# A change to a kernel

A Trainium2 kernel in Tile for eight cores. Each change is traced through the code before it is run; then its result is given, and at the end why.

## The inputs

From the reference program:

~~~python
D_MODEL = 1024
BATCH = 1
SEQ = 512
DEPTH = 2
GRID_W = 64
CTX_LEN = 256
N_RET_HEADS = 4
RET_HEAD_DIM = 128
N_GLA_HEADS = 4
GLA_KEY_DIM = 64
GLA_VAL_DIM = 128
GLA_GATE_RANK = 16
GLA_GATE_NORM = 16.0
D_FF = 4 * D_MODEL
CHUNK = 64
ROPE_BASE = 10000.0
LN2 = 0.6931471805599453
EPS = 1e-6
RET_W = N_RET_HEADS * RET_HEAD_DIM
GLA_K = N_GLA_HEADS * GLA_KEY_DIM
GLA_V = N_GLA_HEADS * GLA_VAL_DIM
MIX_W = RET_W + GLA_V
IN_SPLITS = (RET_W, RET_W, RET_W, RET_W, GLA_K, GLA_K, GLA_V, GLA_V, GLA_GATE_RANK, GLA_GATE_RANK)
IN_W = 4 * RET_W + 2 * GLA_K + 2 * GLA_V + 2 * GLA_GATE_RANK
kernel_name = 'hybrid_retention_gla_dit_block'
_drawn_inputs = setup_float32
def setup_float32(seed: int = 0) -> dict:
    key = jax.random.key(0)
    ks = jax.random.split(key, 17)
    f32 = jnp.float32
    def nrm(k, shape, s):
        return jax.random.normal(k, shape, f32) * s
    heads = jnp.arange(N_RET_HEADS, dtype=f32)
    base = jnp.stack([-(5.0 + heads) * LN2, -(5.5 + heads) * LN2], axis=0)
    ret_decay = base[None] + nrm(ks[8], (DEPTH, 2, N_RET_HEADS), 0.01)
    return {
        'x': nrm(ks[0], (BATCH, SEQ, D_MODEL), 1.0),
        'c': nrm(ks[1], (BATCH, D_MODEL), 1.0),
        'ctx': nrm(ks[2], (BATCH, CTX_LEN, D_MODEL), 1.0),
        'c_ctx': nrm(ks[3], (D_MODEL,), 1.0),
        'ada_w': nrm(ks[4], (DEPTH, D_MODEL, 6 * D_MODEL), 0.5 * D_MODEL ** -0.5),
        'ada_b': nrm(ks[5], (DEPTH, 6 * D_MODEL), 0.02),
        'norm1_g': 1.0 + nrm(ks[6], (DEPTH, D_MODEL), 0.02),
        'w_in': nrm(ks[7], (DEPTH, D_MODEL, IN_W), D_MODEL ** -0.5),
        'ret_decay': ret_decay,
        'gla_gate_up': nrm(ks[9], (DEPTH, 2, GLA_GATE_RANK, GLA_K), GLA_GATE_RANK ** -0.5),
        'gla_gate_b': nrm(ks[10], (DEPTH, 2, GLA_K), 0.1),
        'gla_norm_g': 1.0 + nrm(ks[11], (DEPTH, GLA_VAL_DIM), 0.02),
        'w_out': nrm(ks[12], (DEPTH, MIX_W, D_MODEL), MIX_W ** -0.5),
        'norm2_g': 1.0 + nrm(ks[13], (DEPTH, D_MODEL), 0.02),
        'w_mlp1': nrm(ks[14], (DEPTH, D_MODEL, D_FF), D_MODEL ** -0.5),
        'w_mlp2': nrm(ks[15], (DEPTH, D_FF, D_MODEL), D_FF ** -0.5),
        'final_g': 1.0 + nrm(ks[16], (D_MODEL,), 0.02),
    }
def setup_float32(seed=0):
    import zlib
    import numpy as np
    out = dict(_drawn_inputs(seed))
    spreads = {}
    factors = {'norm1_g': 5.214,
     'gla_gate_b': 6.107,
     'gla_norm_g': 8.0,
     'norm2_g': 4.362,
     'final_g': 2.843}
    for name, (base, spread) in spreads.items():
        noise = np.random.default_rng([zlib.crc32(name.encode()), seed]).standard_normal(out[name].shape)
        drawn = base * np.exp(spread * noise) if base else spread * noise
        out[name] = jnp.asarray(drawn.astype(out[name].dtype))
    for name, factor in factors.items():
        out[name] = (out[name] * factor).astype(out[name].dtype)
    return out
def setup_inputs():
    return {k: jnp.asarray(v).astype(jnp.bfloat16) for k, v in setup_float32(0).items()}
~~~

## The kernel

This version passes the check below. Parts that the changes do not touch are left out, as marked.

~~~python
import contextlib
import numpy as np
import ml_dtypes
import concourse.bass as bass
from concourse import mybir
ALL8 = ("core_a", "core_b", "hbm")
GROUPS = [list(range(8))]
BF = mybir.dt.bfloat16
F32 = mybir.dt.float32
ACT = mybir.ActivationFunctionType
ALU = mybir.AluOpType
EPS = 1e-6
# ... lines 13 to 22 left out
def _tables():
# ... lines 24 to 33 left out
    mc = np.stack([p <= 63, p > 63, p >= 64, p < 64], 1).astype(float)
    consts = np.concatenate([ident, perm, lf, lb, ones, mc], 1).astype(bf)
    m1 = np.stack([s <= t, s > t], 1)
    mask = np.stack([m1, m1], 1).reshape(128, 512).astype(np.int16)
    rope = np.zeros((2, 128, 2, 512), np.float64)
# ... lines 39 to 45 left out
    rope = rope.astype(bf)
# ... lines 47 to 60 left out
def kernel(tc, ins, outs):
# ... lines 62 to 65 left out
    mask_d = nc.inline_tensor(mask_np, name="maskd")
    rope_d = nc.inline_tensor(rope_np, name="roped")
# ... lines 68 to 74 left out
    kind = within(nc.sync, pid >> 2, 1)
    def after(inst, *anchors):
        for a in anchors:
            if a is not None:
                tc.add_manual_dep(inst.ins, a.ins.name, mybir.DependencyInfo(mybir.DependencyClass.Sync, mybir.DependencyReason.DATA), reason="paced load")
        return inst
    with contextlib.ExitStack() as es:
        P1 = es.enter_context(tc.sbuf_pool(name="per", bufs=1))
        WK = es.enter_context(tc.sbuf_pool(name="wk", bufs=2))
        PS = es.enter_context(tc.psum_pool(name="ps", bufs=1))
        def half(dt=F32, n=512):
            return PS.tile([128, n], dt, name="ps", tag="ps", bufs=6)
        def full():
            return half()
        def longer():
            return PS.tile([128, 512], F32, name="lg", tag="lg", bufs=2)
        dma = nc.sync.dma_start
# ... lines 92 to 100 left out
        dma(out=craw[:, 0:1], in_=ins["c"][0, :].rearrange("(p o) -> p o", o=1))
        dma(out=craw[:, 1:2], in_=ins["c_ctx"][:].rearrange("(p o) -> p o", o=1))
        adma(out=cst[:], in_=consts_d[:, :])
        dma(out=xrow[64:96, :], in_=ins["ctx"][0, :, :])
        pdma(out=rows[0:16, :], in_=ins["norm1_g"].rearrange("l (j p) -> (l j) p", p=128))
        dma(out=xrow[0:32, :], in_=ins["x"][0, bass.ds(pid * 32, 32), :])
        pdma(out=abrow[:], in_=ins["ada_b"].rearrange("l (j p) -> (l j) p", p=128))
        dma(out=xrow[32:64, :], in_=ins["x"][0, bass.ds(pid * 32 + 256, 32), :])
# ... lines 109 to 114 left out
        qs, ks, kb, cA, cB, isgla, isret = (pc[:, i:i + 1] for i in range(7))
# ... lines 116 to 118 left out
        rope = P1.tile([128, 2, 512], BF, name="rope")
        mask = P1.tile([128, 512], mybir.dt.int16, name="mask")
# ... lines 121 to 125 left out
        for l in range(2):
            w_in.append(P1.tile([128, 8, 512], BF, name=f"win{l}"))
            w_o.append(P1.tile([128, 8, 1024], BF, name=f"wo{l}", tag="wo"))
            w_1.append(P1.tile([128, 8, 512], BF, name=f"w1{l}"))
            w_2.append(P1.tile([128, 4, 1024], BF, name=f"w2{l}"))
        recent = []
        def paced(*anchors, **kw):
            i = after(dma(**kw), *anchors, recent[-2] if len(recent) > 1 else None)
            recent.append(i)
            return i
        def load_win(l, blocks, *anchors):
            src = ins["w_in"][l].rearrange("(j p) c -> p j c", p=128)
            for b in blocks:
                n = 64 if b == 1 else 128
                paced(*anchors, out=w_in[l][:, :, b * 128:b * 128 + n], in_=src[:, :, bass.ds(offs[b], n)])
                if b == 1:
                    paced(out=w_in[l][:, :, 192:256], in_=src[:, :, bass.ds(offd, 64)])
        def load_wo(l, *anchors):
            src = ins["w_out"][l].rearrange("(h p) d -> p h d", p=128)
            for i in range(4):
                paced(*anchors, out=w_o[l][:, i * 2:i * 2 + 2, :], in_=src[:, i * 2:i * 2 + 2, :])
        def load_mlp(l, *anchors):
            s1 = ins["w_mlp1"][l].rearrange("(j p) c -> p j c", p=128)
            s2 = ins["w_mlp2"][l].rearrange("(j p) c -> p j c", p=128)
            for i in range(2):
                paced(*anchors, out=w_1[l][:, i * 4:i * 4 + 4, :], in_=s1[:, i * 4:i * 4 + 4, :])
            for i in range(2):
                paced(*anchors, out=w_2[l][:, i * 2:i * 2 + 2, :], in_=s2[:, i * 2:i * 2 + 2, :])
        def load_ada(l, b0, b1, *anchors):
            for c0 in range(b0, b1, 2048):
                paced(*anchors, out=adaw[l][:, c0:c0 + 2048], in_=ins["ada_w"][l, :, c0:c0 + 2048])
        wsrc0 = ins["w_in"][0].rearrange("(j p) c -> p j c", p=128)
        dma(out=w_in[0][:, :, 128:192], in_=wsrc0[:, :, bass.ds(offs[1], 64)])
        dma(out=w_in[0][:, :, 192:256], in_=wsrc0[:, :, bass.ds(offd, 64)])
# ... lines 160 to 179 left out
        mod = [P1.tile([128, 6, 8, 2], F32, name=f"mod{l}") for l in range(2)]
# ... lines 181 to 187 left out
        def ada_send(l, b0, b1):
            n = b1 - b0
            ps = half()
# ... lines 191 to 193 left out
            parts_done.append(nc.vector.tensor_copy(part[:], ps[:, 0:n * 2]))
            allp = P1.tile([128, 8, n * 2], F32, name=f"ma{l}{b0}", tag="adaall", bufs=2)
            allgather(allp[:], part[:], "ada")
            return l, b0, b1, allp
        def ada_sum_pool(l, b0, b1, allp):
            n = b1 - b0
            for k in (4, 2):
                nc.gpsimd.tensor_tensor(allp[:, 0:k, :], allp[:, 0:k, :], allp[:, k:2 * k, :], op=ALU.add)
            mf = mod[l][:].rearrange("p m j s -> p (m j s)")[:, b0 * 2:b1 * 2]
            nc.gpsimd.tensor_tensor(mf, allp[:, 0, :], allp[:, 1, :], op=ALU.add)
            m2 = mod[l][:].rearrange("p m j s -> p (m j) s")[:, b0:b1, :]
            nc.gpsimd.tensor_tensor(m2, m2, adab[:, l * 48 + b0:l * 48 + b1].unsqueeze(2).broadcast_to([128, n, 2]), op=ALU.add)
        def ada_sum(l, b0, b1, allp):
            n = b1 - b0
            mf = mod[l][:].rearrange("p m j s -> p (m j s)")[:, b0 * 2:b1 * 2]
            nc.vector.tensor_reduce(mf, allp[:].rearrange("p r f -> p f r"), axis=mybir.AxisListType.X, op=ALU.add)
            m2 = mod[l][:].rearrange("p m j s -> p (m j) s")[:, b0:b1, :]
            nc.vector.tensor_tensor(m2, m2, adab[:, l * 48 + b0:l * 48 + b1].unsqueeze(2).broadcast_to([128, n, 2]), op=ALU.add)
        S = [[P1.tile([128, 8, 2], F32, name=f"S{l}{w}") for w in range(2)] for l in range(2)]
        def mkS(l, w):
# ... lines 214 to 220 stand in the diff
        N0 = [2, 4, 0]
        x = [P1.tile([128, 8, 32], F32, name=f"x{g}") for g in range(3)]
        es.enter_context(tc.manual_schedule(engines={mybir.EngineType.PE, mybir.EngineType.SP}))
        ada00 = ada_send(0, 0, 16)
        after(dma(out=w_in[0][:, :, 0:128], in_=wsrc0[:, :, bass.ds(offs[0], 128)]), parts_done[0])
        dma(out=pc[:], in_=pc_d[bass.ds(pid, 1), :, :].rearrange("o p f -> (o p) f"))
        dma(out=up[96:112, :, 0:64], in_=ins["gla_gate_up"][:, 0, :, bass.ds(head * 64, 64)].rearrange("l r f -> r l f"))
        dma(out=up[112:128, :, 64:128], in_=ins["gla_gate_up"][:, 1, :, bass.ds(head * 64, 64)].rearrange("l r f -> r l f"))
        dma(out=up[64:65, :, :].rearrange("p l (d f) -> p (l d) f", d=2), in_=ins["gla_gate_b"][:, :, bass.ds(head * 64, 64)].rearrange("l d f -> (l d) f").unsqueeze(0))
        dma(out=rd[:], in_=ins["ret_decay"][:, :, bass.ds(head, 1)].rearrange("l d o -> (l d o)").partition_broadcast(128))
        dma(out=rows[16:32, :], in_=ins["norm2_g"].rearrange("l (j p) -> (l j) p", p=128))
        dma(out=rows[32:40, :], in_=ins["final_g"].rearrange("(j p) -> j p", p=128))
        dma(out=rows[40:42, :], in_=ins["gla_norm_g"][:, :])
        transposed_cols(cols[:, 0:16], rows[0:16, :], 16)
        transposed_cols(adab[:], abrow[:], 96)
        ada_sum(*ada00)
        s_ready = mkS(0, 0)
# ... lines 238 to 240 left out
        for g in (C, A, B):
# ... lines 242 to 253 left out
        hs_ins = {}
        def norm_gather(l, w, g):
# ... lines 256 to 259 left out
            h1 = WK.tile([128, 8, 32], F32, name="h1")
# ... lines 261 to 268 left out
        def scale_gather(l, g):
# ... lines 270 to 290 left out
            nc.scalar.activation(r2[:], ln[:], ACT.Exp, scale=-1.0)
            grs = WK.tile([128, 8, 32], F32, name="grs")
            nc.gpsimd.tensor_tensor(grs[:], mod[l][:, 5, :, st:st + 1].broadcast_to([128, 8, 32]), r2[:].unsqueeze(1).broadcast_to([128, 8, 32]), op=ALU.mult)
            grs_of[g] = grs
            return hT
        def centre_values(l, k):
            wv = w_in[l][:, k * 2:k * 2 + 2, 256:384]
            m = WK.tile([128, 2], F32, name="wvm")
            nc.vector.tensor_reduce(m[:], wv, axis=mybir.AxisListType.X, op=ALU.add)
            nc.vector.tensor_scalar(m[:], m[:], isret, 1.0 / 128, op0=ALU.mult, op1=ALU.mult)
            nc.vector.tensor_tensor(wv, wv, m[:].unsqueeze(2).broadcast_to([128, 2, 128]), op=ALU.subtract)
        class Mix:
            def __init__(self, l, g, hT, ms):
                self.l, self.g, self.hT, self.ms = l, g, hT, ms
                self.need_o = not (l == 1 and g == C)
            def qk(self, parts=(1, 0)):
                w, hT = w_in[self.l], self.hT
                if parts[0] == 1:
                    self.qkr = WK.tile([128, 2, 256], BF, name="qkr", bufs=3)
                    self.anchor = None
                for a in parts:
                    if a == 0 and not self.need_o:
                        continue
                    ps = half()
# ... lines 315 to 326 stand in the diff
                z = half()
                for ch in range(2):
                    nc.tensor.matmul(z[:, ch * 128:(ch + 1) * 128], lhsT=self.qkr[64:128, 1, ch * 128:(ch + 1) * 128], rhs=upz[64:128, self.l, :], start=True, stop=True)
                self.z = z
                ll = self.ll = WK.tile([128, 256], F32, name="ll")
                nc.scalar.activation(ll[:], z[:, 0:256], ACT.Abs)
                nc.scalar.activation(ll[:], ll[:], ACT.Exp, scale=-1.0)
                nc.scalar.activation(ll[:], ll[:], ACT.Ln, bias=1.0)
                if not later:
                    self.log_gate()
            def log_gate(self):
                z, ll = self.z, self.ll
                self.la = WK.tile([128, 2, 2, 64], BF, name="la")
                nc.vector.scalar_tensor_tensor(self.la[:].rearrange("p c d f -> p (c d f)"), z[:, 0:256], 0.0, ll[:], op0=ALU.min, op1=ALU.subtract)
            def vproj(self, later=False):
                w, hT = w_in[self.l], self.hT
                ps = self.vps = half()
                for ch in range(2):
                    for j in range(8):
                        nc.tensor.matmul(ps[:, ch * 128:(ch + 1) * 128], lhsT=hT[:, j, ch * 128:(ch + 1) * 128], rhs=w[:, j, 256:384], start=j == 0, stop=j == 7)
# ... lines 347 to 358 stand in the diff
                self.gc = WK.tile([128, 2, 128], F32, name="gc", bufs=2)
                nc.vector.tensor_scalar(self.gc[:], self.gps[:, 0:256].rearrange("p (c f) -> p c f", c=2), -40.0, None, op0=ALU.max)
            def gate_exp(self):
                self.sg = WK.tile([128, 2, 128], F32, name="sg", tag="sg", bufs=3)
                nc.scalar.activation(self.sg[:], self.gc[:], ACT.Exp, scale=-1.0)
            def gate_ln(self):
                nc.scalar.activation(self.sg[:], self.sg[:], ACT.Ln, bias=1.0)
            def gate_exp2(self):
                nc.scalar.activation(self.sg[:], self.sg[:], ACT.Exp, scale=-1.0)
            def gate_mul(self, eng=None):
                (eng or nc.gpsimd).tensor_tensor(self.sg[:], self.sg[:], self.gc[:], op=ALU.mult)
            def gate_act(self):
                self.gate_clamp()
                self.gate_exp()
                self.gate_ln()
                self.gate_exp2()
                self.gate_mul()
            def rope(self):
                if self.g == C:
                    self.qkx = self.qkr
                    return
                self.rope_mm()
                self.rope_t1(nc.gpsimd if self.l == 0 and self.g == A else nc.vector)
                self.rope_t2()
            def rope_mm(self):
                pr = self.pr = full()
                nc.tensor.matmul(pr[:], lhsT=perm, rhs=self.qkr[:].rearrange("p a t -> p (a t)"), start=True, stop=True)
            def rope_t1(self, eng):
                o = self.g * 256
                self.t1 = WK.tile([128, 2, 256], BF, name="t1")
                eng.tensor_tensor(self.t1[:], self.qkr[:], rope[:, 0:1, o:o + 256].broadcast_to([128, 2, 256]), op=ALU.mult)
            def rope_t2(self):
                o = self.g * 256
                t2 = WK.tile([128, 2, 256], BF, name="t2")
                nc.vector.tensor_tensor(t2[:], self.pr[:].rearrange("p (a t) -> p a t", a=2), rope[:, 1:2, o:o + 256].broadcast_to([128, 2, 256]), op=ALU.mult)
                self.qkx = WK.tile([128, 2, 256], BF, name="qkx")
                nc.vector.tensor_tensor(self.qkx[:], self.t1[:], t2[:], op=ALU.add)
            def decay(self):
                self.cum_mm()
                self.decay_k()
                self.decay_ms()
# ... lines 400 to 408 stand in the diff
                            lt = self.la[:, ch, d, :]
                            nc.tensor.matmul(c4[h * 64:h * 64 + 64, d, ch, :], lhsT=lt, rhs=Lm[d], start=True, stop=True)
                            nc.tensor.matmul(m4[h * 64:h * 64 + 64, d, ch, :], lhsT=lt, rhs=mcol[d], start=True, stop=True)
            def decay_k(self):
                Ek = WK.tile([128, 2, 256], BF, name="Ek")
                for d in range(2):
                    i = self.l * 2 + d
                    nc.scalar.activation(Ek[:, d, :], self.cum[:, d * 256:(d + 1) * 256], ACT.Exp, scale=nesc[:, i:i + 1])
                self.kd = WK.tile([128, 2, 256], BF, name="kd", tag="kd", bufs=3)
                nc.vector.tensor_tensor(self.kd[:], self.qkx[:, 1:2, :].broadcast_to([128, 2, 256]), Ek[:], op=ALU.mult)
            def decay_ms(self):
                ms, xm = self.ms
                n0 = N0[self.g]
                for d in range(2):
                    i = self.l * 2 + d
                    nc.scalar.activation(ms[:, d, n0:n0 + 2, :], self.m4[:, d, :, :], ACT.Exp, scale=esc[:, i:i + 1])
                for d, n, k, nx in {C: [(0, 0, 1, 1), (1, 1, 1, 0)], A: [(0, 1, 2, 2), (1, 3, 1, 2)], B: [(1, 0, 1, 5), (0, 3, 2, 4), (1, 4, 2, 3)]}[self.g]:
                    nc.gpsimd.tensor_tensor(xm[:, d, n:n + k], ms[:, d, n:n + k, 1], ms[:, d, nx:nx + k, 0], op=ALU.mult)
            def decay_q(self):
                self.decay_eq()
                self.decay_qd()
            def decay_eq(self):
                self.Eq = WK.tile([128, 2, 256], BF, name="Eq")
                for d in range(2):
                    i = self.l * 2 + d
                    nc.scalar.activation(self.Eq[:, d, :], self.cum[:, d * 256:(d + 1) * 256], ACT.Exp, scale=esc[:, i:i + 1])
            def decay_qd(self):
                self.qd = WK.tile([128, 2, 256], BF, name="qd", tag="qd", bufs=3)
                eng = nc.gpsimd if self.l == 0 and self.g != B else nc.vector
                eng.tensor_tensor(self.qd[:], self.qkx[:, 0:1, :].broadcast_to([128, 2, 256]), self.Eq[:], op=ALU.mult)
            def kT(self):
                ktp = half(BF, 512)
                for i in range(4):
                    nc.tensor.transpose(ktp[:, i * 128:(i + 1) * 128], self.kd[:, i // 2, (i % 2) * 128:(i % 2 + 1) * 128], ident)
                self.kt = WK.tile([128, 4, 128], BF, name="kt")
                nc.vector.tensor_copy(self.kt[:].rearrange("p a f -> p (a f)"), ktp[:])
            def kv_(self):
# ... lines 446 to 456 left out
            def mask_half(self, ch):
                v = slice(ch * 256, ch * 256 + 256)
                nc.vector.copy_predicated(am[self.g][:, v], mask[:, v], self.scp[:, v])
            def scores(self, behind=None, halves=False):
                scp = self.scp = full()
                for i in range(4):
                    ch, d = i // 2, i % 2
# ... lines 464 to 470 left out
        class Scan:
# ... lines 472 to 476 left out
            def step(self, d, i, eng=None):
                self.e(d, i)
                self.s(d, i, eng)
# ... lines 480 to 499 left out
        class Out:
# ... lines 501 to 511 left out
            def post(self):
# ... lines 513 to 520 left out
        def stats(o):
# ... lines 522 to 533 left out
            o.rstd = WK.tile([128, 2], F32, name="rstd")
# ... lines 535 to 538 left out
        def gated(o):
            o.y = WK.tile([128, 2, 128], BF, name="y", bufs=3)
            for c in range(2):
                nc.vector.scalar_tensor_tensor(o.y[:, c, :], o.cols[c], o.mup[:, c:c + 1], o.m.sg[:, c, :], op0=ALU.subtract, op1=ALU.mult)
        def stats_centred(o):
            o.cols = [o.op[:, c * 128:(c + 1) * 128] for c in range(2)]
            for c in range(2):
                junk = WK.tile([128, 128], BF, name="junk")
                nc.scalar.activation(junk[:], o.cols[c], ACT.Square, scale=128 ** -0.5, accum_out=o.rstd[:, c:c + 1])
        def rstd_act(r):
            nc.scalar.activation(r, r, ACT.Ln, bias=epsb)
            nc.scalar.activation(r, r, ACT.Exp, scale=-0.5)
        def gated_centred(o):
            o.y = WK.tile([128, 2, 128], BF, name="y", bufs=3)
            nc.vector.tensor_tensor(o.y[:].rearrange("p c f -> p (c f)"), o.op[:, 0:256], o.m.sg[:].rearrange("p c f -> p (c f)"), op=ALU.mult)
        def diag(o, eng=None):
            o.dg = WK.tile([128, 2, 128], BF, name="dg", bufs=3)
            if eng is None:
                nc.scalar.activation(o.dg[:, 0, :], ident, ACT.Copy, scale=o.rstd[:, 0:1])
            else:
                eng.tensor_scalar(o.dg[:, 0, :], ident, o.rstd[:, 0:1], None, op0=ALU.mult)
            nc.vector.tensor_scalar(o.dg[:, 1, :], ident, o.rstd[:, 1:2], None, op0=ALU.mult)
        def warm(n):
            ps = half()
            for _ in range(n):
                nc.tensor.matmul(ps[:], lhsT=ident, rhs=cst[:, 0:512], start=True, stop=True)
        def gated_add(ps3, g, gate, j0=0, per_token=None):
            n = ps3.shape[1]
            tmp = WK.tile([128, n, 32], F32, name="gt", tag=f"gt{n}")
            gv = per_token[:, j0:j0 + n, :] if per_token is not None else gate[:, j0:j0 + n, ST[g]:ST[g] + 1].broadcast_to([128, n, 32])
            nc.vector.tensor_tensor(tmp[:], ps3, gv, op=ALU.mult)
            nc.vector.tensor_tensor(x[g][:, j0:j0 + n, :], x[g][:, j0:j0 + n, :], tmp[:], op=ALU.add)
        def y_send(l, ysrc, groups, stream):
            n = 32 * len(groups)
# ... lines 573 to 590 stand in the diff
            return sb
        def shift_bias(l, sb):
            ps = half()
            for f in range(4):
                for j in range(8):
                    nc.tensor.matmul(ps[:, f * 2:f * 2 + 2], lhsT=w_1[l][:, j, f * 128:(f + 1) * 128], rhs=sb[:, j, :], start=j == 0, stop=j == 7)
# ... lines 597 to 601 left out
        class Mlp:
            def __init__(self, l, g, hT, bias=None):
                self.l, self.g, self.hT, self.bias = l, g, hT, bias
                self.irs, self.grs = (irs_of[g], grs_of[g]) if bias is not None else (None, None)
                self.hid = WK.tile([128, 4, 256], BF, name="hid")
                self.msrc = None
                self.squares = []
            def up_(self, f2):
                for f in (f2 * 2, f2 * 2 + 1):
                    ps = half()
# ... lines 612 to 614 left out
                    if self.bias is not None:
# ... lines 616 to 626 left out
            def down(self, j2):
# ... lines 628 to 644 left out
            def send(self):
                self.mdst = [WK.tile([128, 8, 128], BF, name="mdst", tag=f"mdst{h}", bufs=2) for h in range(2)]
                with tc.collective(replica_groups=GROUPS, shared_outs=[m[:] for m in self.mdst], sems=2, stream=f"r{self.g}") as cc:
                    incs = []
                    for h in range(2):
                        src = self.msrc[h][:].rearrange("p s j t -> p s (j t)")
                        incs.append(cc.remote_dma_broadcast_einops(self.mdst[h][:], src, remote_sem=cc.sems[h], rearrange="R p S f -> S p R f"))
# ... lines 652 to 657 left out
            def sum(self):
                for h in range(2):
                    ps = half()
                    for r in range(8):
                        nc.tensor.matmul(ps[:, 0:128], lhsT=ident, rhs=self.mdst[h][:, r, :], start=r == 0, stop=r == 7)
                    gated_add(ps[:, 0:128].rearrange("p (j t) -> p j t", j=4), self.g, mod[self.l][:, 5, :, :], h * 4, self.grs)
        class Final:
# ... lines 665 to 676 left out
            def turn(self):
# ... lines 678 to 680 left out
                tp = half(BF, 512)
# ... lines 682 to 684 left out
                nc.scalar.activation(rs[:], sums[:, 0:1], ACT.Ln, bias=epsb)
                nc.scalar.activation(rs[:], rs[:], ACT.Exp, scale=-0.5)
                self.os_ = WK.tile([128, 256], BF, name="os", bufs=2)
                nc.vector.tensor_scalar(self.os_[:], tp[:, 0:256], rs[:], None, op0=ALU.mult)
            def store(self):
# ... lines 690 to 692 left out
                if g == A:
# ... lines 694 to 697 left out
                for h, eng in enumerate((nc.sync, nc.scalar)):
                    p = slice(h * 64, h * 64 + 64)
                    allgather(og[p], self.os_[p], f"h{g}{h}")
                for h, eng in enumerate((nc.sync, nc.scalar)):
                    p = slice(h * 64, h * 64 + 64)
                    eng.dma_start(out=dst[p], in_=og[p])
# ... lines 704 to 709 stand in the diff
        upz = P1.tile([128, 2, 128], BF, name="upz")
        gn = P1.tile([128, 2], F32, name="gn")
        lg0 = P1.tile([128, 4], F32, name="lg0")
        lg = P1.tile([128, 4], F32, name="lg")
        esc = P1.tile([128, 4], F32, name="esc")
        nesc = P1.tile([128, 4], F32, name="nesc")
        with tc.issue_after(hs_ins[B].ins):
            nc.vector.tensor_copy(cols[:, 16:42], cps[:, 16:42])
            nc.vector.tensor_scalar(upz[:], up[:], isgla, None, op0=ALU.mult)
            nc.vector.tensor_scalar(gn[:], cols[:, 40:42], isgla, isret, op0=ALU.mult, op1=ALU.add)
        with tc.issue_after(rs_ins[B].ins):
            nc.scalar.activation(lg0[:], rd[:], ACT.Exp)
            nc.scalar.activation(lg[:], lg0[:], ACT.Ln, scale=-1.0, bias=1.0)
        with tc.issue_after(hs_ins[B].ins):
            nc.vector.tensor_scalar(esc[:], lg[:], cA, cB, op0=ALU.mult, op1=ALU.add)
            nc.vector.tensor_scalar(nesc[:], esc[:], -1.0, None, op0=ALU.mult)
        am = [P1.tile([128, 512], BF, name=f"am{g}") for g in range(3)]
        for g in range(3):
            nc.gpsimd.memset(am[g][:], 0.0)
        yc = P1.tile([128, 8, 32], BF, name="yc")
        y0 = P1.tile([128, 8, 64], BF, name="y0")
        ms0 = [P1.tile([128, 2, 6, 2], F32, name="ms0"), P1.tile([128, 2, 6], F32, name="xm0")]
        m0 = {g: Mix(0, g, h0[g], ms0) for g in (C, A, B)}
# ... lines 733 to 892 stand in the diff
            scan1.s(1, 0)
            scan1.s(0, 1, pool)
            scan1.s(0, 2, pool)
            b_.qk((0,))
            a_.gate_exp()
            b_.cum_mm()
            b_.rope_mm()
            b_.rope_t1(nc.vector)
            b_.gate_clamp()
            b_.rope_t2()
            b_.decay_k()
            b_.decay_ms()
            a_.gate_ln()
            b_.vproj()
            a_.scores()
            b_.gate_exp()
            b_.decay_eq()
            b_.kT()
            b_.gate_ln()
            scan1.s(0, 3, pool)
            a_.gate_exp2()
            b_.gate_exp2()
            a_.gate_mul()
            b_.decay_qd()
            b_.kv_()
            scan1.s(1, 1)
            scan1.step(1, 2)
            scan1.step(0, 4, pool)
            b_.gate_mul()
            b_.scores(halves=True)
            b_.mask_half(1)
            scan1.step(1, 3)
            b_.mask_half(0)
            scan1.step(1, 4)
            ob.o(1)
            oa.o(1)
            rstd = WK.tile([128, 4], F32, name="rstd4")
            for k, o in enumerate((ob, oa)):
                o.rstd = rstd[:, k * 2:k * 2 + 2]
                stats_centred(o)
                gated_centred(o)
            rstd_act(rstd[:])
            bps = shift_bias(1, sb1)
            diag(ob)
            diag(oa, nc.gpsimd)
            ob.post()
            oa.post()
            bf1 = shift_evac(1, bps)
# ... lines 941 to 947 stand in the diff
        h2[B] = scale_gather(1, B)
        ma, mb = Mlp(1, A, h2[A], bf1), Mlp(1, B, h2[B], bf1)
        fa, fb = Final(A), Final(B)
        ma.up_(0)
        ma.up_(1)
        mb.up_(0)
        for j2 in range(4):
            ma.down(j2)
        mb.up_(1)
        ma.sum()
        mb.down(0)
        mb.down(1)
        fa.norm()
        fa.turn()
        mb.down(2)
        mb.down(3)
        mb.sum()
# ... lines 965 to 968 left out
~~~

## The check

Each version is built for the chip and then run in the instruction-level simulator with its race detector on. The run must end, and the outputs must be finite and agree with the reference within bounds. A version can fail by a data race, a semaphore race, a deadlock, NaN or inf, wrong values, a read of memory that it has not written, or a refusal by the build. The simulator fills memory that was never written with NaN and refuses most reads of bytes that still belong to an earlier tile. Tile gives a tile its slot at its first write; tiles of one tag take their slots in the order in which the code first writes them, while other ready work may be reordered; a deadlock over slots is found when the kernel is built.

## Change 1, to the kernel above

~~~diff
--- before.py
+++ after.py
@@ -214,7 +214,7 @@
             m = mod[l][:, 1 + 3 * w, :, :]
             g = cols[:, w * 16 + l * 8:w * 16 + l * 8 + 8].unsqueeze(2).broadcast_to([128, 8, 2])
             return nc.vector.scalar_tensor_tensor(S[l][w][:], m, 1.0, g, op0=ALU.add, op1=ALU.mult)
-        VEC = {mybir.EngineType.DVE, mybir.EngineType.Activation, mybir.EngineType.Pool}
+        VEC = {mybir.EngineType.DVE, mybir.EngineType.Activation}
         A, B, C = 0, 1, 2
         ST = [0, 0, 1]
         GO = [0, 32, 64]
@@ -315,12 +315,10 @@
                     for j in range(8):
                         i = nc.tensor.matmul(ps[:, 0:256], lhsT=w[:, j, a * 128:(a + 1) * 128], rhs=hT[:, j, :], start=j == 0, stop=j == 7)
                         self.anchor = self.anchor or i
-                    if a == 1 and (self.g == B or self.l == 1 and self.g == A):
+                    if a == 1 and self.g != C:
                         nc.vector.tensor_scalar(self.qkr[:, 1, :], ps[:, 0:256], ks, kb, op0=ALU.mult, op1=ALU.add)
                     elif a == 1:
                         nc.scalar.activation(self.qkr[:, 1, :], ps[:, 0:256], ACT.Identity, scale=ks, bias=kb)
-                    elif self.g == B and self.l == 0:
-                        nc.scalar.activation(self.qkr[:, 0, :], ps[:, 0:256], ACT.Copy, scale=qs)
                     else:
                         nc.vector.tensor_scalar(self.qkr[:, 0, :], ps[:, 0:256], qs, None, op0=ALU.mult)
             def gates(self, later=False):
@@ -347,12 +345,25 @@
                 if not later:
                     self.v_evac()
             def v_evac(self):
+                if self.l == 0:
+                    self.v_mean()
+                self.v_out()
+            def v_mean(self):
+                m = self.vm = WK.tile([128, 2], F32, name="vm")
+                nc.vector.tensor_reduce(m[:], self.vps[:, 0:256].rearrange("p (c f) -> p c f", c=2), axis=mybir.AxisListType.X, op=ALU.add)
+                nc.vector.tensor_scalar(m[:], m[:], isret, -1.0 / 128, op0=ALU.mult, op1=ALU.mult)
+            def v_out(self):
                 self.v = WK.tile([128, 2, 128], BF, name="v", tag="v", bufs=4)
-                nc.scalar.activation(self.v[:].rearrange("p c f -> p (c f)"), self.vps[:, 0:256], ACT.Copy)
-            def gproj(self):
+                if self.l == 1:
+                    nc.scalar.activation(self.v[:].rearrange("p c f -> p (c f)"), self.vps[:, 0:256], ACT.Copy)
+                    return
+                for c in range(2):
+                    nc.scalar.activation(self.v[:, c, :], self.vps[:, c * 128:(c + 1) * 128], ACT.Identity, bias=self.vm[:, c:c + 1])
+            def gproj(self, chunks=(0, 1)):
                 w, hT = w_in[self.l], self.hT
-                self.gps = longer()
-                for ch in range(2):
+                if chunks[0] == 0:
+                    self.gps = longer()
+                for ch in chunks:
                     for j in range(8):
                         nc.tensor.matmul(self.gps[:, ch * 128:(ch + 1) * 128], lhsT=hT[:, j, ch * 128:(ch + 1) * 128], rhs=w[:, j, 384:512], start=j == 0, stop=j == 7)
             def gate_clamp(self):
@@ -400,9 +411,9 @@
                 if self.need_o:
                     self.decay_q()
             def cum_mm(self):
-                cum = self.cum = full()
+                cum = self.cum = longer()
                 c4 = cum[:].rearrange("p (d c t) -> p d c t", d=2, c=2)
-                m4 = self.m4 = half()[:, 0:8].rearrange("p (d c k) -> p d c k", d=2, c=2)
+                m4 = self.m4 = self.z[:, 256:264].rearrange("p (d c k) -> p d c k", d=2, c=2)
                 for d in range(2):
                     for ch in range(2):
                         for h in range(2):
@@ -573,18 +584,15 @@
             yall = P1.tile([128, 8, n], BF, name=f"yall{l}{n}")
             alltoall(yall[:], ysrc[:], stream)
             return yall
-        def w_out_stage(l, yall, g, k=0, later=False):
-            adds = []
-            for h in range(2):
+        def w_out_stage(l, yall, g, k=0, halves=(0, 1)):
+            for h in halves:
                 ps = half()
                 for jj in range(4):
                     j = h * 4 + jj
                     for r in range(8):
                         i = nc.tensor.matmul(ps[:, jj * 32:(jj + 1) * 32], lhsT=w_o[l][:, r, j * 128:(j + 1) * 128], rhs=yall[:, r, k * 32:(k + 1) * 32], start=r == 0, stop=r == 7)
-                adds.append((ps[:, 0:128].rearrange("p (j t) -> p j t", j=4), g, mod[l][:, 2, :, :], h * 4))
-                if not later:
-                    gated_add(*adds[-1])
-            return (lambda: [gated_add(*a) for a in adds]) if later else i
+                gated_add(ps[:, 0:128].rearrange("p (j t) -> p j t", j=4), g, mod[l][:, 2, :, :], h * 4)
+            return i
         def shift_cols(l):
             sb = P1.tile([128, 8, 2], BF, name=f"sb{l}")
             nc.vector.tensor_copy(sb[:], mod[l][:, 3, :, :])
@@ -704,6 +712,8 @@
         h0 = {g: norm_gather(0, 0, g) for g in (C, A, B)}
         for b in (2, 3):
             after(dma(out=w_in[0][:, :, b * 128:(b + 1) * 128], in_=wsrc0[:, :, bass.ds(offs[b], 128)]), hs_ins[C])
+            if b == 2:
+                after(dma(out=rope[:], in_=rope_d[bass.ds(kind, 1), :, :, :].rearrange("o p a t -> (o p) a t")), hs_ins[C])
         warm(8)
         cps = half(BF, 512)
         nc.tensor.transpose(cps[:, 0:42], rows[0:42, :], ident[0:42, 0:42])
@@ -733,160 +743,219 @@
         c_, a_, b_ = m0[C], m0[A], m0[B]
         scan0 = Scan(ms0, m0)
         pool = nc.gpsimd
-        c_.qk()
-        paced(c_.anchor, out=rope[:], in_=rope_d[bass.ds(kind, 1), :, :, :].rearrange("o p a t -> (o p) a t"))
-        paced(c_.anchor, out=mask[:], in_=mask_d[:, :])
-        load_ada(0, 2048, 6144)
-        load_wo(0)
-        load_mlp(0)
-        load_ada(1, 0, 6144)
-        load_win(1, [1, 0, 2, 3])
-        c_.gates()
-        c_.rope()
-        a_.qk()
-        a_.gates()
-        c_.decay()
-        c_.vproj()
-        a_.rope()
-        c_.kT()
-        c_.gproj()
-        c_.kv_()
-        a_.decay()
-        c_.scores()
-        scan0.step(0, 0); scan0.step(1, 0)
-        c_.gate_act()
-        a_.vproj()
-        oc = Out(0, c_, scan0, yc, 0)
-        b_.qk()
-        b_.gates()
-        oc.o()
-        stats(oc)
-        gated(oc)
-        diag(oc)
-        ada01 = ada_send(0, 16, 48)
-        a_.kT()
-        scan0.step(0, 1, pool)
-        b_.rope()
-        b_.vproj()
-        a_.kv_()
-        scan0.step(0, 2, pool)
-        b_.decay()
-        a_.scores()
-        b_.gproj()
-        oc.post()
-        yallc = y_send(0, yc, [C], "yc")
-        ada_sum_pool(*ada01)
-        mkS(0, 1)
-        scan0.step(1, 1); scan0.step(0, 3, pool)
-        with tc.high_priority(300):
+        oa, ob, oc = Out(0, a_, scan0, y0, 0), Out(0, b_, scan0, y0, 32), Out(0, c_, scan0, yc, 0)
+        with tc.manual_schedule(engines=VEC):
+            c_.qk()
+            paced(c_.anchor, out=mask[:], in_=mask_d[:, :])
+            load_ada(0, 2048, 6144)
+            load_wo(0)
+            load_mlp(0)
+            load_ada(1, 0, 6144)
+            load_win(1, [1, 0, 2, 3])
+            c_.gates(later=True)
+            a_.qk((1,))
+            c_.log_gate()
+            a_.qk((0,))
+            a_.rope_t1(pool)
+            c_.cum_mm()
+            c_.rope()
+            c_.decay_k()
+            a_.gates(later=True)
+            a_.rope_mm()
+            c_.vproj(later=True)
+            c_.decay_ms()
+            c_.decay_eq()
+            c_.decay_qd()
+            a_.rope_t2()
+            a_.log_gate()
+            b_.qk((1,))
+            c_.kT()
+            c_.v_mean()
+            a_.cum_mm()
+            a_.decay_k()
+            b_.gates(later=True)
+            b_.qk((0,))
+            b_.rope_t1(pool)
+            c_.v_out()
+            a_.vproj(later=True)
+            b_.log_gate()
+            a_.v_mean()
+            b_.rope_mm()
+            b_.cum_mm()
+            b_.rope_t2()
+            a_.decay_eq()
+            a_.decay_qd()
+            a_.kT()
+            b_.decay_k()
+            a_.v_out()
+            a_.decay_ms()
+            b_.decay_ms()
+            b_.vproj(later=True)
+            b_.v_mean()
             b_.kT()
+            b_.v_out()
+            c_.kv_()
+            a_.kv_()
+            a_.gproj((0,))
+            b_.decay_eq()
+            scan0.e(0, 0)
+            scan0.e(1, 0)
+            scan0.e(0, 1)
+            scan0.e(1, 1)
+            scan0.e(0, 2)
+            scan0.e(0, 3)
+            scan0.s(0, 3, pool)
+            scan0.s(0, 1, pool)
+            scan0.s(0, 2, pool)
             b_.kv_()
-            scan0.step(1, 2); scan0.step(0, 4, pool)
-        with tc.high_priority(300):
-            b_.gate_act()
-            b_.scores(scan0.last)
-            scan0.step(1, 3); scan0.step(1, 4)
-        a_.gproj()
-        a_.gate_act()
-        oa, ob = Out(0, a_, scan0, y0, 0), Out(0, b_, scan0, y0, 32)
-        ob.o(1)
-        with tc.high_priority(600):
-            stats(ob)
+            a_.gproj((1,))
+            a_.gate_clamp()
+            b_.decay_qd()
+            scan0.s(1, 1)
+            a_.gate_exp()
+            scan0.step(1, 2)
+            scan0.step(1, 3)
+            scan0.step(0, 4, pool)
+            scan0.step(1, 4)
+            a_.scores(halves=True)
+            b_.gproj()
+            b_.scores(halves=True)
+            b_.gate_clamp()
+            a_.gate_ln()
+            b_.mask_half(1)
+            b_.gate_exp()
+            b_.mask_half(0)
+            a_.gate_exp2()
+            b_.gate_ln()
+            a_.mask_half(1)
+            a_.mask_half(0)
+            a_.gate_mul()
+            b_.gate_exp2()
+            b_.gate_mul(nc.vector)
+            ada01 = ada_send(0, 16, 48)
+            ob.o(1)
             oa.o(1)
-            stats(oa)
-            gated(ob)
-            gated(oa)
+            c_.gproj()
+            rstd = WK.tile([128, 4], F32, name="rstd4")
+            for k, o in enumerate((ob, oa)):
+                o.rstd = rstd[:, k * 2:k * 2 + 2]
+            stats_centred(ob)
+            gated_centred(ob)
+            stats_centred(oa)
+            gated_centred(oa)
+            rstd_act(rstd[:])
+            c_.scores(halves=True)
             diag(ob)
-            diag(oa)
-        add_c = w_out_stage(0, yallc, C, later=True)
-        with tc.high_priority(600):
+            diag(oa, nc.gpsimd)
+            c_.gate_clamp()
             ob.post()
             oa.post()
             yall = y_send(0, y0, [A, B], "y")
-        add_c()
-        h2 = {C: norm_gather(0, 1, C)}
-        w_out_stage(0, yall, A)
-        mc = Mlp(0, C, h2[C])
-        last = w_out_stage(0, yall, B, 1)
-        h2[A] = norm_gather(0, 1, A)
-        mc.up_(0)
+            scan0.s(0, 0)
+            scan0.s(1, 0)
+            c_.gate_exp()
+            c_.mask_half(0)
+            c_.mask_half(1)
+            c_.gate_ln()
+            c_.gate_exp2()
+            ada_sum(*ada01)
+            mkS(0, 1)
+            oc.o()
+            c_.gate_mul(nc.vector)
+            oc.rstd = WK.tile([128, 2], F32, name="rstd2")[:]
+            stats_centred(oc)
+            gated_centred(oc)
+            rstd_act(oc.rstd)
+            diag(oc)
+            warm(3)
+            w_out_stage(0, yall, A)
+            oc.post()
+        yallc = y_send(0, yc, [C], "yc")
+        w_out_stage(0, yall, B, 1, halves=(0,))
+        h2 = {A: norm_gather(0, 1, A)}
+        w_out_stage(0, yall, B, 1, halves=(1,))
+        w_out_stage(0, yallc, C, halves=(0,))
         h2[B] = norm_gather(0, 1, B)
-        mc.up_(1)
+        last = w_out_stage(0, yallc, C, halves=(1,))
+        ma = Mlp(0, A, h2[A])
+        ma.up_(0)
+        h2[C] = norm_gather(0, 1, C)
+        ma.up_(1)
         for j2 in range(4):
-            mc.down(j2)
+            ma.down(j2)
         load_wo(1, last)
         load_mlp(1)
-        ma, mb = Mlp(0, A, h2[A]), Mlp(0, B, h2[B])
-        ma.up_(0)
+        mc, mb = Mlp(0, C, h2[C]), Mlp(0, B, h2[B])
+        mc.up_(0)
         ada1 = ada_send(1, 0, 48)
-        ma.up_(1)
+        mc.up_(1)
         for k in range(4):
-            with tc.issue_after(ma.squares[k].ins):
+            with tc.issue_after(mc.squares[k].ins):
                 centre_values(1, k)
-        mc.sum()
+        ma.sum()
         ada_sum(*ada1)
         mkS(1, 0)
         mkS(1, 1)
-        ma.down(0)
-        ma.down(1)
-        ma.down(2)
-        ma.down(3)
-        h1 = {C: norm_gather(1, 0, C)}
+        mc.down(0)
+        mc.down(1)
+        h1 = {A: norm_gather(1, 0, A)}
+        mc.down(2)
+        mc.down(3)
         mb.up_(0)
         mb.up_(1)
-        ma.sum()
+        mc.sum()
         sb1 = shift_cols(1)
         ms1 = [P1.tile([128, 2, 6, 2], F32, name="ms1"), P1.tile([128, 2, 6], F32, name="xm1")]
         mb.down(0)
         mb.down(1)
-        h1[A] = norm_gather(1, 0, A)
+        h1[C] = norm_gather(1, 0, C)
         mb.down(2)
         mb.down(3)
         c_ = Mix(1, C, h1[C], ms1)
         a_ = Mix(1, A, h1[A], ms1)
-        c_.qk()
-        c_.vproj()
-        c_.gates()
-        c_.rope()
-        with tc.high_priority(400):
-            mb.sum()
         y1 = P1.tile([128, 8, 64], BF, name="y1")
         with tc.high_priority(400), tc.manual_schedule(engines=VEC):
             a_.qk((1,))
-            c_.cum_mm()
+            a_.qk((0,))
+            a_.gates(later=True)
+            a_.rope_mm()
+            a_.rope_t1(nc.vector)
+            a_.log_gate()
+            a_.rope_t2()
+            mb.sum()
+            a_.cum_mm()
+            c_.qk()
+            c_.rope()
+            a_.decay_k()
             h1[B] = norm_gather(1, 0, B)
             b_ = Mix(1, B, h1[B], ms1)
             m1 = {C: c_, A: a_, B: b_}
             scan1 = Scan(ms1, m1)
             oa, ob = Out(1, a_, scan1, y1, 0), Out(1, b_, scan1, y1, 32)
-            a_.gates(later=True)
-            a_.log_gate()
-            a_.qk((0,))
-            c_.decay_k()
+            c_.gates(later=True)
             a_.vproj()
-            a_.cum_mm()
-            a_.rope_mm()
-            a_.rope_t1(nc.vector)
-            a_.rope_t2()
-            a_.decay_k()
+            c_.log_gate()
+            a_.kT()
+            c_.cum_mm()
             c_.decay_ms()
             a_.decay_ms()
+            c_.decay_k()
             a_.decay_eq()
+            c_.vproj()
             c_.kT()
+            a_.decay_qd()
+            c_.kv_()
+            a_.kv_()
             a_.gproj()
             b_.qk((1,))
-            a_.kT()
-            a_.decay_qd()
-            c_.kv_()
+            a_.gate_clamp()
             b_.gates(later=True)
             b_.gproj()
             scan1.e(0, 0)
             scan1.e(1, 0)
             scan1.e(0, 1)
             scan1.e(1, 1)
-            a_.gate_clamp()
             b_.log_gate()
-            a_.kv_()
             scan1.e(0, 2)
             scan1.e(0, 3)
             scan1.s(0, 0)
@@ -941,7 +1010,6 @@
         yall = y_send(1, y1, [A, B], "y")
         w_out_stage(1, yall, A)
         w_out_stage(1, yall, B, 1)
-        h2 = {}
         with tc.high_priority(200):
             h2[A] = scale_gather(1, A)
         warm(3)
~~~

### Trace

1. Hunks in order.
 - `VEC` loses Pool, so Pool work inside the manual blocks may be reordered.
 - `qk`: some PSUM evacuations move between ScalarE and VectorE.
 - `v_evac` splits into `v_mean` and `v_out` (new tag `vm`), and layer 0 subtracts a token mean. `gproj` takes chunks.
 - `cum_mm`: `cum` moves from tag `ps` (6 slots) to `lg` (2), and `m4` goes into `z[:, 256:264]`.
 - `w_out_stage` takes `halves`, and the `later` lambda goes.
 - The `rope` load moves forward, behind `hs_ins[C]`.
 - Layer 0 is rewritten as a manual block with `stats_centred`. The MLP order becomes A, C, B, layer 1 is reordered, and `h2 = {}` goes.

2. `VEC`. Does freeing Pool lose an ordering? Pool's `s`, `gate_mul`, `xm` and `diag(oa, nc.gpsimd)` work on tiles, so Tile derives their semaphores from the traced accesses. Only timing changes.

3. `qk`. Are the operands legal? `tensor_scalar(..., ks, kb, ...)` reads fp32 PSUM with two pointer scalars, the form B already used. For layer 0 B, q falls to `tensor_scalar(..., qs, None, ...)`. Both write SBUF. Closed.

4. `v_mean`. `self.vps[:, 0:256]` viewed as [128, 2, 128] reduces along X to `m` [128, 2]: one mean per token and chunk. Multiplied by `isret` and -1/128, it is the negative mean for retention cores and 0 for GLA cores. `v_out` adds `self.vm[:, c:c + 1]` as a per-partition bias, and partitions are tokens. `vm` has two slots: c, a, b write in that order, and `c_.v_out()` precedes `b_.v_mean()`, so the third write finds a slot. The outputs are linear in v along the value axis, so they have zero mean over f, which `stats_centred` requires. The old `stats` removed the mean itself; layer 1 centres the weights.

5. `m4` inside `z`. Can the m4 matmuls hit the bank while z is read? `log_gate` reads `z[:, 0:256]` and writes `la`, and every m4 matmul has `lhsT=lt` from `la`. The ScalarE Abs feeds `ll`, also read by `log_gate`. So all z readers finish first. `start=True` clears has_written bits over the bank and quadrants but, per the Trainium skill's PSUM page, not data; each z and m4 result is a single matmul, so no partial sum is lost. Both h values write partitions 0-63 and 64-127, covering what `decay_ms` reads.

6. `lg`, layer 0, two slots. cum_c takes 1 and cum_a takes 2. cum_b needs slot 1, which `c_.decay_eq()` frees, emitted well before `b_.cum_mm()`. gps_a needs slot 2, freed by `a_.decay_eq()` before `a_.gproj((0,))`. gps_b needs cum_b gone: `b_.decay_eq()` precedes `b_.gproj()`. gps_c needs gps_a gone: `a_.gate_clamp()` is earlier. Chunk 1 of a's projection reuses `self.gps` before `gate_clamp` reads it.

7. `lg`, layer 1. cum_a, cum_c; gps_a after `a_.decay_eq()`; gps_b after `c_.decay_k()` (C has no `decay_q`). cum_b is the fifth: gps_a must be clamped, and `a_.gate_clamp()` now stands before `b_.gates`. No cycle.

8. `ps`, six slots, layer 0. At `c_.vproj` the live ones are z_c, z_a, pr_a, vps_c: 4. At `b_.rope_mm`: z_a, z_b, vps_a, pr_b: 4. Each release (`decay_ms`, `v_out`, `rope_t2`) is emitted before the next accumulation of holders. Near the end kv_a, kv_b, scp_a, scp_b may wait, but their readers precede `ada_send`. The body of `kv_` is left out.

9. `kt` has two slots: does b's write deadlock? `b_.kT()` comes before `c_.kv_()`, so VectorE's copy into kt_b waits until `c_.kv_()` has read kt_c. On TensorE only b's transposes stand in front of `c_.kv_`, and they need a `ps` slot, not kt_b. `c_.kv_` needs kt_c and v_c, written earlier. vps_b is freed by ScalarE after `b_.v_mean()`, which precedes the blocked copy; z_a and z_b are freed by ScalarE too. TensorE proceeds, kt_c is released, and the copy goes. It stalls but ends.

10. Other tags, third writer. `ll` and `la` for b need c's released: `c_.log_gate()` and `c_.cum_mm()` come first. `gc` for c needs a's: `a_.gate_mul()` (Pool) precedes `c_.gate_clamp()`. `Eq` and `Ek` for b need c's multiplies, emitted earlier. `qkr`, `kd`, `qd`, `sg`, `y`, `dg` have three slots for three groups. Layer 1 writes a, c, b, and the layer 0 holders are finished.

11. Scan order. Layer 0 emits `s(0, 3, pool)` before `s(0, 1)` and `s(0, 2)`, and `s(0, 0)`, `s(1, 0)` after `step(1, 4)`. Is the recurrence in `s`? Lines 472 to 476 and 480 to 499 are left out. Layer 1 emits e(0, 0) to e(0, 3) before any `s`, and e(1, 1) before `b_.decay_ms()` writes `xm[1, 0]`. Evidence fits `e` carrying the recurrence with the previous `xm`, and `s` only scaling for the next chunk; it does not exclude a chain in `s`. `s(0, 3)` and `s(1, 1)`, which would need B's `xm`, follow `b_.decay_ms()` here. A ring of `e` tiles with few slots would also make a late `s(0, 0)` block `e(0, 4)`; that too is unseen. This stays an open risk.

12. `rope` load: written before any `rope_t1` in program order, on its own tile, so the reads wait on it. `mask` remains loaded before `mask_half`. `am` is zeroed before the block. c's `halves=True` is followed by `mask_half(0)` and `(1)` before `oc.o()`. Closed.

13. Out and statistics. The `Out` objects are built early, as layer 1 builds them before its gates. `o.rstd` is set before `stats_centred`, whose `accum_out` fills both columns before `rstd_act`; `diag` then slices an access pattern. `rstd2` adds a few bytes, as does `vm`; no space sum is needed.

14. Modulation. `ada_sum(*ada01)` and `mkS(0, 1)` precede `w_out_stage(0, yall, A)`, which reads `mod[0][:, 2]`. `yall` does not depend on `oc`, so TensorE waiting for it before `oc.post()` closes no loop across cores. `norm_gather(0, 1, A)` follows both halves of A.

15. MLP rotation. `mdst` has two slots: ma and mc, then mb after `ma.sum()`, so the third send has a slot. `w_o[1]` waits for `last`, now C's second half, the last reader of `w_o[0]`. `mc.squares[k]` needs four entries; the lines filling it are left out, and the previous code took them from another group's object. In layer 1 `mb.sum()` precedes `norm_gather(1, 0, B)`. Dropping `h2 = {}` leaves the dictionary alive and each key used is reassigned.

16. Forecast. No printed line shows a failure. The riskiest new access is `m4` written into z's bank, closed by `lt = self.la[:, ch, d, :]`, which makes those matmuls follow z's readers. The remaining doubt is the late `s(0, 0)` and the unseen scan body, where a deadlock or wrong values could arise. A pass is the likelier result.

Verdict before the run: it passes the check (chance of passing: 77 in 100).

### Result

The version passed the check.

## Why change 1 passed

A near version deadlocked:

~~~text
concourse.bass_interp.DeadlockException: Deadlock detected!
Tile Eq_666 (needed by I-667, InstActivation from kernel.py::444) is waiting for a slot of tag 'Eq' (without tag= or offset=, a tile's tag is its name) of pool 'wk' (bufs=2); all of that tag's slots are held by Eq_457, Eq_663.
If the tiles on a line above must be live at the same time, raise bufs= for their tag or give some of them another tag.
Core 0, ins I-668, InstActivation from kernel.py::444 deadlocked waiting for instruction I-667, InstActivation from kernel.py::444 to start in instruction I-668
[cut]
~~~

From that version to this one (the hunks that bear on the fault; 7 others are left out):

~~~diff
--- before.py
+++ after.py
@@ -768,4 +766,5 @@
             c_.decay_ms()
             c_.decay_eq()
+            c_.decay_qd()
             a_.rope_t2()
             a_.log_gate()
@@ -780,24 +779,24 @@
             c_.v_out()
             a_.vproj(later=True)
-            c_.kv_()
-            a_.decay_ms()
             b_.log_gate()
-            a_.kT()
+            a_.v_mean()
             b_.rope_mm()
             b_.cum_mm()
             b_.rope_t2()
-            a_.v_mean()
+            a_.decay_eq()
+            a_.decay_qd()
+            a_.kT()
             b_.decay_k()
             a_.v_out()
+            a_.decay_ms()
+            b_.decay_ms()
             b_.vproj(later=True)
+            b_.v_mean()
             b_.kT()
+            b_.v_out()
+            c_.kv_()
             a_.kv_()
-            b_.v_mean()
-            b_.v_out()
-            b_.gproj()
-            b_.decay_ms()
+            a_.gproj((0,))
             b_.decay_eq()
-            a_.decay_eq()
-            a_.decay_qd()
             scan0.e(0, 0)
             scan0.e(1, 0)
@@ -810,66 +809,73 @@
             scan0.s(0, 2, pool)
             b_.kv_()
+            a_.gproj((1,))
+            a_.gate_clamp()
             b_.decay_qd()
+            scan0.s(1, 1)
+            a_.gate_exp()
+            scan0.step(1, 2)
+            scan0.step(1, 3)
+            scan0.step(0, 4, pool)
+            scan0.step(1, 4)
+            a_.scores(halves=True)
+            b_.gproj()
+            b_.scores(halves=True)
             b_.gate_clamp()
-            scan0.s(1, 1)
-            ada01 = ada_send(0, 16, 48)
-            scan0.step(1, 2)
-            scan0.step(0, 4, pool)
-            a_.scores()
-            b_.scores(halves=True)
+            a_.gate_ln()
             b_.mask_half(1)
-            scan0.step(1, 3)
             b_.gate_exp()
             b_.mask_half(0)
-            scan0.step(1, 4)
+            a_.gate_exp2()
             b_.gate_ln()
-            a_.gproj()
-            a_.gate_clamp()
+            a_.mask_half(1)
+            a_.mask_half(0)
+            a_.gate_mul()
             b_.gate_exp2()
-            b_.gate_mul()
-            a_.gate_exp()
+            b_.gate_mul(nc.vector)
+            ada01 = ada_send(0, 16, 48)
             ob.o(1)
             oa.o(1)
+            c_.gproj()
             rstd = WK.tile([128, 4], F32, name="rstd4")
             for k, o in enumerate((ob, oa)):
                 o.rstd = rstd[:, k * 2:k * 2 + 2]
             stats_centred(ob)
-            a_.gate_ln()
+            gated_centred(ob)
             stats_centred(oa)
-            a_.gate_exp2()
-            a_.gate_mul(nc.vector)
-            gated_centred(ob)
             gated_centred(oa)
             rstd_act(rstd[:])
+            c_.scores(halves=True)
             diag(ob)
             diag(oa, nc.gpsimd)
+            c_.gate_clamp()
             ob.post()
             oa.post()
             yall = y_send(0, y0, [A, B], "y")
-            c_.gproj()
-            c_.decay_qd()
-            c_.gate_clamp()
+            scan0.s(0, 0)
+            scan0.s(1, 0)
             c_.gate_exp()
-            c_.scores()
-            scan0.s(0, 0, pool)
-            scan0.s(1, 0)
-            oc.o()
+            c_.mask_half(0)
+            c_.mask_half(1)
             c_.gate_ln()
             c_.gate_exp2()
+            ada_sum(*ada01)
+            mkS(0, 1)
+            oc.o()
+            c_.gate_mul(nc.vector)
             oc.rstd = WK.tile([128, 2], F32, name="rstd2")[:]
             stats_centred(oc)
-            c_.gate_mul(nc.vector)
             gated_centred(oc)
             rstd_act(oc.rstd)
             diag(oc)
-            ada_sum_pool(*ada01)
-            mkS(0, 1)
+            warm(3)
             w_out_stage(0, yall, A)
             oc.post()
         yallc = y_send(0, yc, [C], "yc")
-        w_out_stage(0, yall, B, 1)
+        w_out_stage(0, yall, B, 1, halves=(0,))
         h2 = {A: norm_gather(0, 1, A)}
-        last = w_out_stage(0, yallc, C)
+        w_out_stage(0, yall, B, 1, halves=(1,))
+        w_out_stage(0, yallc, C, halves=(0,))
         h2[B] = norm_gather(0, 1, B)
+        last = w_out_stage(0, yallc, C, halves=(1,))
         ma = Mlp(0, A, h2[A])
         ma.up_(0)
~~~

The easiest break was tag `Eq`, which has two slots in pool `wk` (the default `bufs=2`) and serves three groups in layer 0. A slot returns only when `decay_qd`, the reader of that `Eq`, has run.

The passing code writes `Eq` in the order c, a, b. `c_.decay_qd()` stands right after `c_.decay_eq()`, and `a_.decay_qd()` right after `a_.decay_eq()`. When `b_.decay_eq()` asks for a slot, c's reader has already been emitted.

The near version emitted c, b, a, with `c_.decay_qd()` only after `y_send`. Its message says Eq_666 waits while Eq_457 and Eq_663 hold both slots; in that write order these are a's tile against c's and b's.

Pool, which runs `c_.decay_qd()` in layer 0, is outside `VEC` in the passing code; even if it was so in the near version, whose `VEC` line is not printed, reordering could not help. Tiles of one tag are first written in code order, so c's `qd` had to follow a's and b's. a's `qd` reads a's `Eq`, so a's `Eq` waited for c's `qd` and c's `qd` waited for a's. b's `qd` also stood behind a's, so b's `Eq` was not freed either.

The rule on slots and write order is the checker's stated one. By the check's text, a cycle of this kind is found when the kernel is built, before the simulator run.

On a chip. No chip run of this version is shown, and a pass in the simulator leaves that open.

The trace in hindsight. Step 10 decided the case: "`Eq` and `Ek` for b need c's multiplies, emitted earlier" is the near version's fault, closed correctly. It did not name `c_.decay_qd()` or the write order of tag `qd`, and step 16 ranked the `m4` access as riskier. Recounted: two `Eq` slots for three writers, three `qd` slots, and at most one `Eq` still unread when b's is written. Steps 8, 9, 11 and 15 rested partly on left-out bodies. The pass settles step 11's doubt over the late `scan0.s(0, 0)` and step 15's over `mc.squares`, for the simulator only.

To carry over. When a reorder separates the write of a two-slot tile from its only reader, check that the reader comes before the third write of that tag, or else that it does not have to wait for that write, by data, engine order or tag order (as step 9 found for `kt`). Check also that the reader's own output tag does not order it behind that third writer; an engine free to reorder does not escape that.
